# A change to a kernel

A Trainium2 kernel in raw Bass. Each change is traced through the code before it is run; then its result is given, and at the end why.

## The inputs

From the reference program:

~~~python
D_MODEL = 1024
BATCH = 1
SEQ = 1024
DEPTH = 1
DEC_BATCH = 1
DEC_SEQ = 32
PAST_LEN = 1024
CHUNK = 64
SSM_WIDTH = D_MODEL // 2
SSM_GROUP_CH = 16
SSM_GROUPS = SSM_WIDTH // SSM_GROUP_CH
SSM_STATE = 64
POOL_WIDTH = D_MODEL // 2
POOL_WINDOWS = (2, 4, 8, 16)
POOL_GROUPS = len(POOL_WINDOWS)
POOL_GROUP_CH = POOL_WIDTH // POOL_GROUPS
POOL_OUT_CH = D_MODEL // POOL_GROUPS
POOL_HIST = max(POOL_WINDOWS) - 1
IN_WIDTH = SSM_WIDTH + POOL_WIDTH + 2 * D_MODEL
D_FF = -(-8 * D_MODEL // (3 * 256)) * 256
RMS_EPS = 1e-6
A_RE_MAX = -1e-4
kernel_name = "s5_pool_gated_hybrid_stream_step"
~~~

The reference program's inputs, by name, type and shape:

~~~text
x_prompt: float32 [1, 1024, 1024]
x_sample: float32 [1, 32, 1024]
state_ssm_re: float32 [1, 1, 32, 64]
state_ssm_im: float32 [1, 1, 32, 64]
state_pool: float32 [1, 1, 15, 512]
g_mix: float32 [1, 1024]
w_in: float32 [1, 1024, 3072]
ssm_a_re: float32 [1, 32, 64]
ssm_a_im: float32 [1, 32, 64]
ssm_log_dt: float32 [1, 32]
ssm_b_re: float32 [1, 32, 64, 16]
ssm_b_im: float32 [1, 32, 64, 16]
ssm_c_re: float32 [1, 32, 16, 64]
ssm_c_im: float32 [1, 32, 16, 64]
ssm_d: float32 [1, 32, 16]
w_glu_a: float32 [1, 512, 1024]
w_glu_b: float32 [1, 512, 1024]
pool_w: float32 [1, 4, 128, 256]
pool_scale: float32 [1, 1024]
w_out: float32 [1, 1024, 1024]
g_ffn: float32 [1, 1024]
w_ffn_gate: float32 [1, 1024, 2816]
w_ffn_up: float32 [1, 1024, 2816]
w_ffn_down: float32 [1, 2816, 1024]
g_final: float32 [1024]
~~~

## The kernel

This version passes the check below. Parts that the changes do not touch are left out, as marked.

~~~python
from contextlib import ExitStack
import numpy as np
import concourse.bass as bass
from concourse import mybir
from concourse.alu_op_type import AluOpType as ALU
F32 = mybir.dt.float32
F32R = mybir.dt.float32r
I32 = mybir.dt.int32
ACT = mybir.ActivationFunctionType
ds = bass.ds
P = 128
D = 1024
SEQ, DEC = 1024, 32
T = SEQ + DEC
KD = D // P
BLK = T // 3
TT = -(-T // P)
W_SSM = W_POOL = D // 2
KS = W_SSM // P
G, H, NS = 32, 16, 64
PAIRS = G // 2
L = 8
NC = T // L
NCP = SEQ // L
NCG = NC + 1
SLOTS = NCG + 1
SEG, STEPS = 8, NCP // 8
WINDOWS = (2, 4, 8, 16)
HIST = 15
FF = 2816
FCH = FF // P // 2
EPS = 1e-6
XT_SLOTS = 4
SLAB = 8 * P
GELU_C = 2.0 * 0.7978845608028654
GELU_S = 0.044715 ** 0.5
TWO_PI = (6.28125, 0.0019350051879882812, 3.019916050561733e-07)
LN2 = (0.693359375, -2.12194440e-4)
EXP_POLY = [1.0 / 5040, 1.0 / 720, 1.0 / 120, 1.0 / 24, 1.0 / 6, 0.5, 1.0]
MAGIC = 12582912.0
S_GATE, T_GATE = 4, 4
S_POOL, T_POOL = 12, 12
S_GLU, T_GLU = 28, 32
S_OUT, T_OUT = 36, 48
S_FFN, T_FFN = 44, 56
S_DOWN, T_DOWN = 48, 60
T_LAST = T_DOWN + 8
HALF = T // 2
HB = HALF // 2
KH = KD // 2
PIECE = KH * P
N_LOOP = (FCH - 3) // 2
B11, T1, T2, B21, T3, B22, T4 = range(7)
S_COPY, P5_COPY, U2_COPY, U3_COPY = 1, 2, 3, 4
C11, C22, C12, C21 = 1, 2, 3, 4
CHUNKS = ((0, 384), (384, 384), (768, 288))
def hybrid_layer(nc, t_in, t_out):
    ctx = ExitStack()
    with ctx:
        def sb(name, shape, dt=F32, stack=ctx):
            return stack.enter_context(nc.sbuf_tensor(name, shape, dt))
        def overlay(*tensors):
            with ExitStack() as stack:
                return [sb(n, s, d, stack) for n, s, d in tensors]
        def sem(name):
            return ctx.enter_context(nc.semaphore(name))
        ident = sb("ident", [P, P])
        ones = sb("ones", [P, P])
        inv_count = sb("inv_count", [P, 4, 16])
        gains = sb("gains", [P, 4, KD])
        stage = sb("stage", [P, 2, SLAB])
        w_hi = sb("w_hi", [P, 2, SLAB], F32R)
        w_lo = sb("w_lo", [P, 2, SLAB], F32R)
        rstd_row = sb("rstd_row", [P, T])
        ss = sb("ss", [P, 4, TT])
        a8pow = sb("a8pow", [P, 2, STEPS, PAIRS])
        neg_a = sb("neg_a", [P, 2, PAIRS])
        pool_hist = sb("pool_hist", [P, 4, HIST])
        d_skip = sb("d_skip", [2 * H, PAIRS])
        eye2 = sb("eye2", [2 * H, H])
        out_state = sb("out_state", [P, 2, 2, PAIRS])
        zeros = sb("zeros", [P, 16])
        state0 = sb("state0", [P, 2, PAIRS])
        head = sb("head", [P, 16])
        base = ExitStack()
        x_hi = sb("x_hi", [P, KD, T], F32R, base)
        x_lo = sb("x_lo", [P, KD, T], F32R, base)
        U, S, TO, CA, W, UT, pl_hi, pl_lo, gate_t = overlay(
            ("U", [P, G, NCG], F32),
            ("S", [P, 2, PAIRS, SLOTS], F32),
            ("TO", [P, G, P], F32),
            ("CA", [P, 2, PAIRS, (L + 1) * H], F32),
            ("W", [P, 2, PAIRS, P], F32),
# ... lines 94 to 97 left out
        _, WT = overlay(("pad1", [P, G * NCG], F32), ("WT", [P, 2, PAIRS, P], F32))
# ... lines 99 to 123 left out
        _, YT = overlay(("pad9", [P, q_space], F32), ("YT", [P, KS, L, NCG], F32))
# ... lines 125 to 143 left out
        _, raw_a = overlay(("pad22", [P, lo_at], F32), ("raw_a", [P, 18, HALF], F32))
        _, low_a = overlay(("pad27", [P, lo_at], F32), ("low_a", [P, 18, HALF], F32R))
# ... lines 146 to 154 left out
        psum = ctx.enter_context(nc.psum_tensor("psum", [P, 8, 512], F32))
        bank_a, bank_b, aux = psum[:, 0:3, :], psum[:, 3:6, :], psum[:, 6:8, :]
        A3, B3 = bank_a[:, :, 0:BLK], bank_b[:, :, 0:BLK]
        def gate_at(n):
            return (gate0, gate1)[n][:, :] if n < 2 else gate_s[:, n % 2, :]
        def at_tile(buf, n):
            return buf[:, n, :] if isinstance(n, int) else buf[:, ds(n, 1), :].rearrange("p a t -> p (a t)")
        def last_bank(i):
            c = CHUNKS[i // KD][1]
            return (bank_a if i % 6 < 3 else bank_b)[:, i % 3, 0:c]
        def chunk(buf, i):
            c0, c = CHUNKS[i // KD]
            return buf[:, i % KD, c0:c0 + c]
        def sq_slot(i):
            b, n = i // KD, i % KD
            j = n - 3 if n > 5 else (5 * b + n - 1) % 3
            return sq_five[:, j, 0:CHUNKS[b][1]]
        def sq_adds(b):
            return KD - 1 + 5 * b
        def halves(buf_a, buf_b, j):
            if j == T4:
                return [(buf_a[:, 16:18, :], 0), (buf_b[:, 8:10, :], 2)]
            if j in (T3, B22):
                return [(buf_b[:, 4 * (j - T3):4 * (j - T3) + 4, :], 0)]
            return [(buf_a[:, 4 * j:4 * j + 4, :], 0)]
        def op_tile(j, k):
            ap, k0 = [h for h in halves(low_a, low_b, j) if h[1] <= k][-1]
            return op_hi[:, 4 * j + k, :], ap[:, k - k0, :]
        def raw_tile(j, k):
            ap, k0 = [h for h in halves(raw_a, raw_b, j) if h[1] <= k][-1]
            return ap[:, k - k0, :]
        def couple(q):
            return psum[:, 2 * q:2 * q + 2, 0:HB]
        def b2(ap):
            return ap.rearrange("p (b t) -> p b t", b=2)
# ... lines 190 to 196 left out
        def raw_piece(st, m, h):
            return pairs_at[st][:, m, h * PIECE:(h + 1) * PIECE]
        def product_raw(st, i):
            return (raw_piece(st, 0, 0), sum1[:, :], sum2, raw_piece(st, 0, 1), raw_piece(st, 0, 0), raw_piece(st, 0, 1),
                    raw_piece(st, 1, 1))[i]
        def quarter(q):
            return {C11: (0, 0), C12: (0, 1), C21: (1, 0), C22: (1, 1)}[q]
        def at_quarter(buf, q):
            m, h = quarter(q)
            return buf[:, m, h * HALF:(h + 1) * HALF]
        def fb(i, par):
            return 36 * i + (14 + 18 * par)
        def pb(i, par):
            return 44 * i + (14 + 22 * par)
        def gate_pair(i, par):
            return 4 * i + (2 + 2 * par)
        FB_END, PB_END = fb(N_LOOP, 0), pb(N_LOOP, 0)
        UP_END = 2 * FCH - 3
        def b3(ap):
            return ap.rearrange("p (b t) -> p b t", b=3)
# ... lines 217 to 246 left out
        ss_turned, hg_hi_ready, hg_lo_ready, sq_ready, sq_used = (
            sem("ss_turned"), sem("hg_hi_ready"), sem("hg_lo_ready"), sem("sq_ready"), sem("sq_used"))
        fs_ready, fh_ready, f_hi_ready, f_lo_ready = (
            sem("fs_ready"), sem("fh_ready"), sem("f_hi_ready"), sem("f_lo_ready"))
        norm_ready, t1_ready, t2_ready, t3_ready, t4_ready = (
            sem("norm_ready"), sem("t1_ready"), sem("t2_ready"), sem("t3_ready"), sem("t4_ready"))
        op_hi_ready, op_lo_ready = sem("op_hi_ready"), sem("op_lo_ready")
        pair_in, sums_ready = [sem("pair_in0"), sem("pair_in1")], sem("sums_ready")
        piece_hi, piece_lo = sem("piece_hi"), sem("piece_lo")
# ... lines 256 to 270 left out
        u_dram = nc.dram_tensor("u_scratch", [W_SSM, L, NCG], F32).ap()
        y_dram = nc.dram_tensor("y_scratch", [W_SSM, L, NCG], F32).ap()
        gate_dram = nc.dram_tensor("gate_scratch", [D, T], F32).ap()
        mp_dram = nc.dram_tensor("mp_scratch", [D, T], F32).ap()
        x_p, x_s = t_in["x_prompt"][0], t_in["x_sample"][0]
        def tok(tt):
            return min(P, T - tt * P)
        def slab3(slot):
            return stage[:, slot, :].rearrange("p (k n) -> p k n", n=P)
        def spill_mp(sp, g):
            for r in range(2):
                n = 2 * g + r
                sp.wait_ge(evac_done, T_POOL + 5 * g + 4 + r)
                sp.dma_start(mp_dram[n * P:(n + 1) * P, :], gate_t[:, r, :]).then_inc(mp_out[r], 16)
        block = ctx.enter_context(nc.Block())
        @block.sync
        def _(sp):
            def slab(s, slot, pieces):
                if not (isinstance(s, int) and s < 2):
                    sp.wait_ge(lo_ready, s - 1)
                for i, (dst, src) in enumerate(pieces):
                    sp.dma_start(dst, src).then_inc(stage_in[slot], 16)
            def load_xs(k):
                sp.dma_start(xs[:, k, :], xT[k * P:(k + 1) * P, :]).then_inc(xs_in[k], 16)
# ... lines 295 to 323 left out
            def gate_slab(n):
                c0 = 2 * W_SSM + n * P
                slab(S_GATE + n, n % 2, [(slab3(n % 2), w_in[:, :, c0:c0 + P])])
            def spill_gate(n):
                sp.wait_ge(gs_sig, n + 1)
                sp.dma_start(gate_dram[n * P:(n + 1) * P, :], gate_at(n)).then_inc(gate_out[n % 2], 16)
# ... lines 330 to 358 left out
            def pool_slab(g, i):
                c0 = W_SSM + g * P if i == 0 else 2 * W_SSM + D + (2 * g + i - 1) * P
                slab(S_POOL + 4 * g + i, i % 2, [(slab3(i % 2), w_in[:, :, c0:c0 + P])])
            def pool_w_slab(g):
                slab(S_POOL + 4 * g + 3, 1, [(stage[:, 1, 0:2 * P], pool_w[g])])
            def glu_slab(n):
                half = slab3(n % 2)
                slab(S_GLU + n, n % 2, [(half[:, 0:4], w_a[:, :, n * P:(n + 1) * P]),
                                        (half[:, 4:8], w_b[:, :, n * P:(n + 1) * P])])
# ... lines 368 to 414 left out
            def load_pair(st, w, f):
                for m in range(2):
                    sp.dma_start(pairs_at[st][:, m, :].rearrange("p (k n) -> p k n", n=P),
                                 w[:, :, ds(f * P + m * P, P)]).then_inc(pair_in[st], 16)
            def load_down(st, f):
                for r in range(2):
                    sp.dma_start(pairs_at[st][:, r, :].rearrange("p (k n) -> p k n", n=4 * P),
                                 w_d[:, ds(f, 2), r * 4 * P:(r + 1) * 4 * P]).then_inc(pair_in[st], 16)
# ... lines 423 to 457 left out
        def _(pe):
# ... lines 459 to 472 left out
            ALL = [(k * P, k) for k in range(KD)]
# ... lines 474 to 526 left out
            def pool_group(g):
                s0, t0 = 4 * g + S_POOL, 5 * g + T_POOL
                odd, even = (bank_b, bank_a) if g % 2 else (bank_a, bank_b)
                pe.wait_ge(lo_ready, s0 + 1)
                tile(t0, odd, 0, ALL, x_hi, x_lo)
                pe.wait_ge(lo_ready, s0 + 2)
                tile(t0 + 1, even, 1, ALL, x_hi, x_lo)
                pe.wait_ge(lo_ready, s0 + 3)
                tile(t0 + 2, odd, 0, ALL, x_hi, x_lo)
                pe.wait_ge(lo_ready, s0 + 4)
                pe.wait_ge(pooled_lo, g + 1)
                hi, lo = pl_hi[:, :].unsqueeze(1), pl_lo[:, :].unsqueeze(1)
                tile(t0 + 3, even, 1, [(0, 0)], hi, lo)
                tile(t0 + 4, odd, 1, [(P, 0)], hi, lo)
            def turn_v():
                pe.wait_ge(u_in, 16 * L)
# ... lines 543 to 607 left out
            for r, banks in enumerate((bank_a, bank_b)):
                pe.wait_ge(lo_ready, S_FFN + 3 + r)
                tile(T_FFN + 2 + r, banks, r, ALL, hg_hi, hg_lo)
            def down_first(n, r):
                if n % 4 == 0 and r == 0:
                    pe.wait_ge(lo_ready, S_DOWN + 1 + n // 4)
                if r == 0:
                    pe.wait_ge(evac_done, T_DOWN + n - 1)
                col = (4 * r + n % 4) * P
                for step, (w, x) in enumerate(((w_hi, f_hi), (w_hi, f_lo), (w_lo, f_hi))):
                    for b in range(3):
                        mm = pe.matmul((bank_b if n % 2 else bank_a)[:, b, 0:BLK], w[:, n // 4, col:col + P],
                                       x[:, r, b * BLK:(b + 1) * BLK], start=(r == 0 and step == 0),
                                       stop=(r == 1 and step == 2))
                if r:
                    mm.then_inc(tile_done, 1)
            def product(j, slot, q, first):
                out = couple(q)
                for k in range(KH):
                    hi, lo = op_tile(j, k)
                    for step, (w, x) in enumerate(((w_hi4, hi), (w_hi4, lo), (w_lo4, hi))):
                        for b in range(2):
                            mm = pe.matmul(out[:, b, :], w[:, slot, k * P:(k + 1) * P], x[:, b * HB:(b + 1) * HB],
                                           start=(first and k == 0 and step == 0), stop=(k == KH - 1 and step == 2),
                                           skip_group_check=True)
                mm.then_inc(prod_done, 1)
            def pair(p, f, s0, banks, free, fresh=False):
                qa, qb, qc = banks
                for i, j in enumerate((B11, T1, T2, B21, T3, B22, T4)):
                    if i in free:
                        pe.wait_ge(*free[i])
                    pe.wait_ge(piece_lo, f + i + 1)
                    if fresh:
                        pe.wait_ge(op_lo_ready, i + 1)
                    if i == 2:
                        pe.wait_ge(copied, 4 * p + S_COPY)
                    if i == 4:
                        pe.wait_ge(copied, 4 * p + U2_COPY)
                    if i == 6:
                        pe.wait_ge(copied, 4 * p + U3_COPY)
                    product(j, (s0 + i) % 4, (qb, qc, qb, qa, qb, qc, qb)[i], i in (0, 1, 3))
            def down(p, f, s0, d, n):
                if n == 0:
                    pe.wait_ge(c_taken, 4 * p + C11)
                elif n == 1:
                    pe.wait_ge(c_taken, 4 * p + C21)
                else:
                    pe.wait_ge(down_added, 8 * d + (n - 1))
                if n % 4 == 0:
                    pe.wait_ge(piece_lo, f + n // 2 + 2)
                for r in range(2):
                    slot = (s0 + 2 * (n // 4) + r) % 4
                    for step, (w, x) in enumerate(((w_hi4, f_hi), (w_hi4, f_lo), (w_lo4, f_hi))):
                        for b in range(3):
                            mm = pe.matmul((bank_b if n % 2 else bank_a)[:, b, 0:BLK], w[:, slot, (n % 4) * P:(n % 4 + 1) * P],
                                           x[:, r, b * BLK:(b + 1) * BLK], start=(r == 0 and step == 0),
                                           stop=(r == 1 and step == 2))
                mm.then_inc(prod_done, 1)
            pe.wait_ge(f_lo_ready, 1)
            for n in range(2):
                down_first(n, 0)
            pe.wait_ge(f_lo_ready, 2)
            for n in range(2):
                down_first(n, 1)
            for n in range(2, KD):
                for r in range(2):
                    down_first(n, r)
# ... lines 675 to 743 left out
        def _(act):
# ... lines 745 to 749 left out
            def landed(s):
                return 16 * (s // 2 + 1) + (64 if s >= S_OUT else 16 * ((s - S_GLU) // 2 + 1) if s >= S_GLU else 0)
            def half(s, h):
                act.wait_ge((second_in if h else stage_in)[s], 16)
                cols = slice(h * SLAB // 2, (h + 1) * SLAB // 2)
                act.activation(w_hi[:, s, cols], stage[:, s, cols], ACT.Copy).then_inc(hi_ready if h else first_half, 1)
            def take_hi(k):
                act.wait_ge(xs_in[k], 16)
                act.activation(x_hi[:, k, :], xs[:, k, :], ACT.Copy, scale=gains[:, 0, k:k + 1]).then_inc(x_hi_ready, 1)
            def square(tt):
                act.wait_ge(x_in[tt], 16)
                row = x_t[0:tok(tt), tt % XT_SLOTS, :]
                act.activation(row, row, ACT.Square, accum_out=ss[0:tok(tt), 0, tt:tt + 1]).then_inc(x_squared, 1)
# ... lines 763 to 795 left out
            def root(n):
                act.wait_ge(ms_ready, n)
                act.activation(ss[:, 1, :], ss[:, 0, :], ACT.Sqrt).then_inc(root_ready, 1)
# ... lines 799 to 804 left out
            def gate(n):
                act.wait_ge(evac_done, T_GATE + n + 1)
                act.activation(gate_at(n), gate_at(n), ACT.Sigmoid).then_inc(gs_sig, 1)
            def split_gate(n):
                split(S_GATE + n, n % 2, landed(S_GATE + n), T_GATE + n - 1)
# ... lines 810 to 825 left out
            def sigmoid_p(g, r):
                act.wait_ge(evac_done, 5 * g + T_POOL + 2 + r)
                act.activation(gate_t[:, r, :], gate_t[:, r, :], ACT.Sigmoid).then_inc(gp_sig, 1)
            act.wait_ge(gate_out[1], 16)
# ... lines 830 to 839 left out
            for n in (6, 7):
                split(S_POOL + n - (KD - 2), n % 2, landed(S_POOL + n - (KD - 2)), T_POOL + n - (KD - 1))
                gate(n)
            def stack_states():
# ... lines 844 to 856 left out
            def gelu(pair):
                for n in pair:
                    act.wait_ge(yt_in[n], 16)
                    if n >= 2:
                        act.wait_ge(y_val, n - 1)
                    act.activation(ge_a[:, n % 2, :], YT[:, n].rearrange("p j c -> p (j c)"), ACT.Square,
                                   scale=GELU_S).then_inc(y_sq, 1)
                for n in pair:
                    act.wait_ge(y_arg, n + 1)
                    act.activation(ge_b[:, n % 2, :], ge_a[:, n % 2, :], ACT.Sigmoid, scale=GELU_C).then_inc(y_sig, 1)
                for n in pair:
                    act.wait_ge(y_val, n + 1)
                    act.activation(y_hi[:, n, :], ge_c[:, n % 2, :], ACT.Copy).then_inc(y_hi_ready, 1)
# ... lines 870 to 875 left out
            for g in range(4):
                s0, t0 = 4 * g + S_POOL, 5 * g + T_POOL
                split(s0 + 2, 0, landed(s0 + 2), t0 + 1)
                if g == 1:
                    stack_states()
# ... lines 881 to 883 left out
                act.dma_start(t_out["pool"][:, 1, g, :], UP[:, T + HIST:T + 2 * HIST]).then_inc(pool_out, 16)
                split(s0 + 3, 1, landed(s0 + 3), t0 + 2, cols=2 * P)
                sigmoid_p(g, 0)
                if g == 2:
                    gelu((0, 1))
                split(s0 + 4, 0, landed(s0 + 4), t0 + 3)
                sigmoid_p(g, 1)
                split(s0 + 5, 1, landed(s0 + 5), t0 + 5)
                if g == 1:
                    take_y()
# ... lines 894 to 900 left out
            def squares(n, i0, src):
                if n >= 3:
                    act.wait_ge(sq_used, i0 + n - 2)
                act.activation(sq[:, n % 2, :] if n else sq_sum[:, :], src, ACT.Square).then_inc(sq_ready, 1)
# ... lines 905 to 909 left out
            def sig_f(t_gate):
                act.wait_ge(evac_done, t_gate + 1)
                act.activation(f_s[:, :], f_g[:, :], ACT.Sigmoid).then_inc(fs_ready, 1)
            def hi_f(r, count, to=f_hi):
                act.wait_ge(fh_ready, count)
                act.activation(to[:, r, :], f_h[:, :], ACT.Copy).then_inc(f_hi_ready, 1)
# ... lines 916 to 923 left out
            hi_f(1, 2)
            def op_high(j):
                if j in (B11, B21, B22):
                    act.wait_ge(norm_ready, {B11: KD // 2, B21: KD, B22: KD}[j])
                else:
                    act.wait_ge(*{T1: (t1_ready, 1), T2: (t2_ready, 1), T3: (t3_ready, 1), T4: (t4_ready, 2)}[j])
                for raw, k in halves(raw_a, raw_b, j):
                    ins = act.activation(op_hi[:, 4 * j + k:4 * j + k + raw.shape[1], :], raw, ACT.Copy)
                ins.then_inc(op_hi_ready, 1)
            def high(st, i, slot, done, sums=None, arrived=None):
                if arrived is not None:
# ... lines 935 to 939 left out
            SUMS = {1: 1, 2: 2, 4: 3, 5: 4}
            def pair_high(st, i, slot, done, p, arrived=None):
                high(st, i, slot, done, 4 * p + SUMS[i] if i in SUMS else None, arrived)
            def down_high(st, j, slot, done, arrived=None):
                if arrived is not None:
                    act.wait_ge(pair_in[st], arrived)
                act.wait_ge(prod_done, done)
                act.activation(w_hi4[:, slot % 4, :], raw_piece(st, j // 2, j % 2), ACT.Copy).then_inc(piece_hi, 1)
            def keep(to, q, done):
                act.wait_ge(prod_done, done)
                act.activation(b2(to), couple(q), ACT.Copy).then_inc(copied, 1)
            def sig_q(q, c, p):
                act.wait_ge(c_taken, 4 * p + q)
                act.wait_ge(sig_used, 4 * c + (q - 1))
                act.activation(part_g, at_quarter(gs, q), ACT.Sigmoid).then_inc(sig_ready, 1)
            def hi_q(q, c, p, to=f_hi):
                if q == C21:
                    act.wait_ge(c_taken, 4 * p + C21)
                else:
                    act.wait_ge(q_ready, 3 * c + q)
                act.activation(at_quarter(to, q), at_quarter(gs, q), ACT.Copy).then_inc(q_hi, 1)
            def gate_first(p, f0, st, s0, b, banks):
                qa, qb, qc = banks
                keep(part_s, qb, b + 1)
                pair_high(st, 4, s0 + 4, (prod_done, b + 1), p)
                keep(part_5, qc, b + 2)
                pair_high(st, 5, s0 + 5, (prod_done, b + 2), p)
                keep(part_u, qb, b + 3)
                pair_high(st, 6, s0 + 6, (prod_done, b + 3), p)
            def keep_gate_u3(p, qb, b):
                act.wait_ge(c_taken, 4 * p + C11)
                keep(part_s, qb, b + 5)
            def up_first(p, st, s0, b, banks, c):
                gate_first(p, None, st, s0, b, banks)
            act.wait_ge(tile_done, T_FFN + 4)
            op_high(B11)
            op_high(T1)
            pair_high(1, 0, 0, (tile_done, T_DOWN + 4), 0, 32)
            pair_high(1, 1, 1, (tile_done, T_DOWN + 4), 0)
            for j in (T2, B21, T3, B22):
                op_high(j)
            pair_high(1, 2, 2, (tile_done, T_DOWN + 8), 0)
            pair_high(1, 3, 3, (tile_done, T_DOWN + 8), 0)
            op_high(T4)
            gate_first(0, 0, 1, 0, 0, (1, 3, 0))
            pair_high(0, 0, 3, (prod_done, 4), 1, 32)
            keep_gate_u3(0, 3, 0)
            sig_q(C11, 0, 0)
            pair_high(0, 1, 4, (prod_done, 5), 1)
            sig_q(C22, 0, 0)
            pair_high(0, 2, 5, (prod_done, 6), 1)
            pair_high(0, 3, 6, (prod_done, 7), 1)
            sig_q(C12, 0, 0)
            sig_q(C21, 0, 0)
            def up_phase(p, st, s0, b, banks, c, coming, to=f_hi):
                qa, qb, qc = banks
                gate_first(p, None, st, s0, b, banks)
                coming(0)
                hi_q(C11, c, p, to)
                act.wait_ge(sig_used, 4 * c + 4)
                keep(part_g, qb, b + 5)
                coming(1)
                hi_q(C22, c, p, to)
                coming(2)
                hi_q(C12, c, p, to)
                coming(3)
                hi_q(C21, c, p, to)
            up_phase(1, 0, 3, 7, (0, 1, 3), 0,
                     lambda j: pair_high(1, j, 14 + j, (prod_done, 11 + j), 2, None if j else 64))
            with act.Fori(0, N_LOOP) as i:
                for par in range(2):
                    p, s0, b = gate_pair(i, par), (14 + 18 * par) % 4, pb(i, par)
                    c = 2 * i + (1 + par)
                    st = 1 - par
# ... lines 1014 to 1049 left out
            def chunk_root(b):
                act.wait_ge(ms_ready, 3 + b)
                cols = slice(3 * b, 3 * b + 3)
                act.activation(ss[:, 1, cols], ss[:, 0, cols], ACT.Sqrt).then_inc(root_ready, 1)
# ... lines 1054 to 1064 left out
                    chunk_root(b - 1)
            chunk_root(2)
        @block.gpsimd
        def _(pool):
            def lo(s, slot, cols=SLAB, hi=w_hi, to=w_lo):
                pool.wait_ge(hi_ready, s + 1)
                pool.tensor_tensor(to[:, slot, 0:cols], stage[:, slot, 0:cols], hi[:, slot, 0:cols],
                                   ALU.subtract).then_inc(lo_ready, 1)
            for s in range(8):
                lo(s, s % 2)
            pool.wait_ge(wt_ready, 1)
            pool.wait_ge(gate_out[0], 16)
            pool.memset(TO[:, :, :], 0.0).then_inc(to_zero, 1)
            for s in range(8, S_GLU):
                lo(s, s % 2, 2 * P if s >= S_POOL and s % 4 == 3 else SLAB)
            with pool.Fori(0, (S_OUT + 2 - S_GLU) // 2) as i:
                for r in range(2):
                    lo(2 * i + (S_GLU + r), r)
            for n in range(KD):
                lo(S_OUT + n + 2, n % 2)
                if n:
                    pool.wait_ge(sq_ready, n + 1)
                    if n >= 2:
                        pool.wait_ge(sq_used, n - 1)
                    pool.tensor_tensor(sq_sum[:, :], sq_sum[:, :], sq[:, n % 2, :], ALU.add).then_inc(sq_used, 1)
            for s in range(S_FFN + 2, S_DOWN + 2):
                lo(s, s % 2)
            def t_sum(j, a, b, ready):
                for (out, k), in zip(halves(raw_a, raw_b, j)):
                    n = out.shape[1]
                    ins = pool.tensor_tensor(out, halves(raw_a, raw_b, a)[0][0][:, k:k + n, :],
                                             halves(raw_a, raw_b, b)[0][0][:, k:k + n, :], ALU.subtract)
                    ins.then_inc(ready, 1)
            pool.wait_ge(t1_ready, 1)
            pool.wait_ge(norm_ready, KD)
            t_sum(T3, B22, T3, t3_ready)
            pool.wait_ge(t2_ready, 1)
            t_sum(T4, B21, T2, t4_ready)
            def low(st, i, slot, count):
                pool.wait_ge(piece_hi, count)
                pool.tensor_tensor(w_lo4[:, slot % 4, :], product_raw(st, i), w_hi4[:, slot % 4, :],
                                   ALU.subtract).then_inc(piece_lo, 1)
            def pair_low(st, s0, f, p, arrived):
                a11, a12, a21, a22 = [raw_piece(st, m, h) for m in range(2) for h in range(2)]
                pool.wait_ge(pair_in[st], arrived)
                pool.tensor_tensor(sum1[:, :], a21, a22, ALU.add).then_inc(sums_ready, 1)
                pool.wait_ge(sums_ready, 4 * p + 1)
                pool.tensor_tensor(sum2, sum1[:, :], a11, ALU.subtract).then_inc(sums_ready, 1)
                low(st, 0, s0, f + 1)
                pool.wait_ge(sums_ready, 4 * p + 2)
                pool.wait_ge(piece_lo, f + 1)
                pool.tensor_tensor(a11, a11, a21, ALU.subtract).then_inc(sums_ready, 1)
                for i in (1, 2, 3):
                    low(st, i, s0 + i, f + i + 1)
                pool.wait_ge(piece_lo, f + 4)
                pool.tensor_tensor(a12, a12, sum2, ALU.subtract).then_inc(sums_ready, 1)
                pool.wait_ge(sums_ready, 4 * p + 4)
                for i in (4, 5, 6):
                    low(st, i, s0 + i, f + i + 1)
                pool.wait_ge(piece_lo, f + 7)
            def down_low(st, s0, f):
                for j in range(4):
                    pool.wait_ge(piece_hi, f + j + 1)
                    pool.tensor_tensor(w_lo4[:, (s0 + j) % 4, :], raw_piece(st, j // 2, j % 2), w_hi4[:, (s0 + j) % 4, :],
                                       ALU.subtract).then_inc(piece_lo, 1)
            pair_low(1, 0, 0, 0, 32)
            pair_low(0, 3, 7, 1, 32)
# ... lines 1132 to 1151 left out
        def _(dve):
            steps = [0]
            def then(ins):
                steps[0] += 1
                ins.then_inc(dve_step, 1)
                dve.wait_ge(dve_step, steps[0])
            def tt_(out, a, b, op):
                return dve.tensor_tensor(out, a, b, op)
            MUL, ADD, SUB = ALU.mult, ALU.add, ALU.subtract
# ... lines 1161 to 1208 left out
            def scale_u(n):
                dve.wait_ge(evac_done, n + 1)
                tt_(UT[:, n, :, :], UT[:, n, :, :], rstd_u[:, :, :], MUL).then_inc(u_scaled, 1)
# ... lines 1212 to 1249 left out
            def bc_h(ap):
                return ap.unsqueeze(2).to_broadcast([P, PAIRS, H])
            dve.wait_ge(bc_in, 32)
            t1, t2 = [tmp_a[:, i * PAIRS * H:(i + 1) * PAIRS * H].rearrange("p (q h) -> p q h", h=H) for i in range(2)]
            cmul(BB[:, 0], BB[:, 1], bc_h(q[13]), bc_h(q[14]), b_raw[:, 0], b_raw[:, 1], t1, t2)
            for comp in range(2):
                for g2 in range(2):
                    half = slice(64 * g2, 64 * g2 + 64)
                    dve.tensor_copy(BD[half, comp, :, 16 * g2:16 * g2 + 16], BB[half, comp])
            def powers(tab, n, t1, t2):
                k = 1
                while k < n:
                    last = [tab[:, c, k - 1, :].unsqueeze(1).to_broadcast([P, k, PAIRS]) for c in range(2)]
                    cmul(tab[:, 0, k:2 * k, :], tab[:, 1, k:2 * k, :], tab[:, 0, 0:k, :], tab[:, 1, 0:k, :],
                         last[0], last[1], t1[:, 0:k, :], t2[:, 0:k, :])
                    k *= 2
            tp1, tp2 = pt[:, 14:22, :], pt[:, 22:30, :]
            powers(PW[:, :, 1:L + 1, :], L, tp1, tp2)
            dve.wait_ge(x_squared, TT)
            inverse_root(1, ss[:, 0, :], diag)
            def scale_all_u():
                take_rows(1, bank_b)
                dve.tensor_copy(rstd_u[:, :, 0:NCP], rstd_row[:, 0:SEQ].rearrange("p (c j) -> p j c", j=L))
                dve.memset(rstd_u[:, :, NCP:NCP + 1], 0.0)
                dve.memset(UT[:, :, :, NCP:NCP + 1], 0.0)
                then(dve.tensor_copy(rstd_u[:, :, NCP + 1:NCG], rstd_row[:, SEQ:T].rearrange("p (c j) -> p j c", j=L)))
                for n in range(KS):
                    scale_u(n)
                dve.wait_ge(u_scaled, KS)
            def gate(n):
                dve.wait_ge(tile_done, T_GATE + n + 1)
                if n >= 2:
                    dve.wait_ge(gate_out[n % 2], 16 * (n // 2))
                tt_(b3(gate_at(n)), bank3(T_GATE + n), b3(rstd_row[:, :]), MUL).then_inc(evac_done, 1)
            def bank3(t):
                return B3 if t % 2 else A3
            def take_pool(g):
                t0 = 5 * g + T_POOL
                banks = bank_b if t0 % 2 else bank_a
                if g == 0:
                    for q in gate_out:
                        dve.wait_ge(q, 16 * 4)
                    dve.wait_ge(inv_in, 64)
                    then(dve.memset(UP[:, 0:HIST], 0.0))
                else:
                    dve.wait_ge(pool_out, 32 * g)
                then(dve.tensor_copy(UP[:, HIST + SEQ:2 * HIST + SEQ], pool_hist[:, g, :]))
                dve.wait_ge(tile_done, t0 + 1)
                tt_(UP[:, HIST:HIST + 2 * BLK].rearrange("p (b t) -> p b t", b=2), banks[:, 0:2, 0:BLK],
                    rstd_row[:, 0:2 * BLK].rearrange("p (b t) -> p b t", b=2), MUL)
                tt_(UP[:, HIST + 2 * BLK:HIST + SEQ], banks[:, 2, 0:BLK - DEC], rstd_row[:, 2 * BLK:SEQ], MUL)
                tt_(UP[:, 2 * HIST + SEQ:], banks[:, 2, BLK - DEC:BLK], rstd_row[:, SEQ:], MUL).then_inc(evac_done, 1)
                dve.wait_ge(evac_done, t0 + 1)
                src, dst = UP, sum_a
                for k in range(g + 1):
                    sh = 1 << k
                    lo_i = 2 * sh - 1
                    then(tt_(dst[:, lo_i:], src[:, lo_i:], src[:, lo_i - sh:T + 2 * HIST - sh], ADD))
                    src, dst = dst, (sum_b if dst is sum_a else sum_a)
                w = WINDOWS[g]
                dve.scalar_tensor_tensor(dst[:, 0:SEQ], src[:, HIST:HIST + SEQ], 1.0 / w, UP[:, HIST:HIST + SEQ], MUL, SUB)
                dve.scalar_tensor_tensor(dst[:, SEQ:T], src[:, 2 * HIST + SEQ:], 1.0 / w, UP[:, 2 * HIST + SEQ:], MUL, SUB)
                then(tt_(head[:, :], src[:, HIST:HIST + 16], inv_count[:, g, :], MUL))
                tt_(dst[:, 0:16], head[:, :], UP[:, HIST:HIST + 16], SUB).then_inc(pooled_ready, 1)
                dve.wait_ge(pooled_hi, g + 1)
                tt_(pl_lo[:, :], dst[:, 0:T], pl_hi[:, :], SUB).then_inc(pooled_lo, 1)
            big = [P, PAIRS, L + 1, H]
            def big_of(t):
                return t[:, 0:PAIRS * 9 * H].rearrange("p (q k h) -> p q k h", q=PAIRS, h=H)
            pw = [PW[:, c].rearrange("p k q -> p q k").unsqueeze(3).to_broadcast(big) for c in range(2)]
            ct = [CT[:, c].unsqueeze(2).to_broadcast(big) for c in range(2)]
            ca = [CA[:, c].rearrange("p q (k h) -> p q k h", h=H) for c in range(2)]
            tt_(big_of(tmp_a), ct[0], pw[0], MUL)
            then(tt_(big_of(tmp_b), ct[1], pw[1], MUL))
            then(tt_(ca[0], big_of(tmp_a), big_of(tmp_b), SUB))
            scale_all_u()
            gate(0)
            tt_(big_of(tmp_a), ct[0], pw[1], MUL)
            then(tt_(big_of(tmp_b), ct[1], pw[0], MUL))
            dve.scalar_tensor_tensor(CA[:, 1].rearrange("p q c -> p (q c)"), tmp_a[:, :], -1.0, tmp_b[:, :], MUL,
                                     SUB).then_inc(ca_ready, 1)
            mid = [P, PAIRS, L, H]
            def mid_of(t):
                return t[:, 0:PAIRS * L * H].rearrange("p (q k h) -> p q k h", q=PAIRS, h=H)
            pw = [PW[:, c, 0:L, :].rearrange("p k q -> p q k").unsqueeze(3).to_broadcast(mid) for c in range(2)]
            bb = [BB[:, c].unsqueeze(2).to_broadcast(mid) for c in range(2)]
# ... lines 1336 to 1358 left out
            def mark(ins):
                steps[0] += 1
                ins.then_inc(dve_step, 1)
                return steps[0]
# ... lines 1363 to 1365 left out
                def f(ap):
                    return ap.rearrange("p (c q s) -> p c q s", c=2, q=PAIRS) if len(shape) == 4 else \
                        ap.rearrange("p (c q) -> p c q", c=2)
                def bc(ap, like):
                    return ap.unsqueeze(2).to_broadcast(like) if len(shape) == 4 else ap
# ... lines 1371 to 1382 left out
            def scan_steps(i0, i1, scratch=(sc_a, sc_b)):
                for i in range(i0, i1):
                    advance(both[:, :, :, :, i], both[:, :, :, :, i - 1], 0, scratch)
            def scan_ends(s0, s1):
                for s in range(s0, s1):
                    advance(both[:, :, :, s, STEPS - 1], both[:, :, :, s - 1, STEPS - 1], STEPS - 1)
            def scan_sample():
                for k in range(NCP + 2, SLOTS):
                    advance(S[:, :, :, k], S[:, :, :, k - 1], 0)
            FILLS = ((0, 6), (6, 5), (11, 5))
            def scan_fill(c, parts):
                for q0, w in parts:
                    shape = [P, w, SEG - 1, STEPS - 1]
                    n = w * (SEG - 1) * (STEPS - 1)
                    end = [x[:, q0:q0 + w, 0:SEG - 1, STEPS - 1].unsqueeze(3).to_broadcast(shape) for x in seg]
                    apw = [a8pow[:, k, 0:STEPS - 1, q0:q0 + w].rearrange("p i q -> p q i").unsqueeze(2).to_broadcast(shape)
                           for k in range(2)]
                    u1 = sc_a[:, 0:n].rearrange("p (q s i) -> p q s i", q=w, s=SEG - 1)
                    u2 = sc_b[:, 0:n].rearrange("p (q s i) -> p q s i", q=w, s=SEG - 1)
                    dst = seg[c][:, q0:q0 + w, 1:SEG, 0:STEPS - 1]
                    tt_(u1, end[0], apw[c], MUL)
                    then(tt_(u2, end[1], apw[1 - c], MUL))
                    then(tt_(sc_a[:, 0:n], sc_a[:, 0:n], sc_b[:, 0:n], SUB if c == 0 else ADD))
                    if q0 == 11:
                        tt_(dst, dst, u1, ADD).then_inc(s_ready, 1)
                        dve.wait_ge(s_ready, c + 1)
                    else:
                        then(tt_(dst, dst, u1, ADD))
# ... lines 1411 to 1423 left out
            scan_steps(13, STEPS)
            scan_ends(1, SEG)
            scan_sample()
            def gelu(pair):
                for n in pair:
                    y = YT[:, n].rearrange("p j c -> p (j c)")
                    dve.wait_ge(y_sq, n + 1)
                    dve.scalar_tensor_tensor(ge_a[:, n % 2, :], ge_a[:, n % 2, :], 1.0, y, ADD, MUL).then_inc(y_arg, 1)
                for n in pair:
                    dve.wait_ge(y_sig, n + 1)
                    if n >= 2:
                        dve.wait_ge(y_hi_ready, n - 1)
                    s = ge_b[:, n % 2, :].rearrange("p (j c) -> p j c", c=NCG)
                    c = ge_c[:, n % 2, :]
                    tt_(c[:, 0:SEQ].rearrange("p (c j) -> p j c", j=L), YT[:, n, :, 0:NCP], s[:, :, 0:NCP], MUL)
                    tt_(c[:, SEQ:T].rearrange("p (c j) -> p j c", j=L), YT[:, n, :, NCP + 1:], s[:, :, NCP + 1:],
                        MUL).then_inc(y_val, 1)
                for n in pair:
                    dve.wait_ge(y_hi_ready, n + 1)
                    tt_(y_lo[:, n, :], ge_c[:, n % 2, :], y_hi[:, n, :], SUB).then_inc(y_lo_ready, 1)
            def pool_gate(g, r):
                t = 5 * g + T_POOL + 1 + r
                dve.wait_ge(tile_done, t + 1)
                if g:
                    dve.wait_ge(mp_out[r], 16 * g)
                tt_(b3(gate_t[:, r, :]), bank3(t), b3(rstd_row[:, :]), MUL).then_inc(evac_done, 1)
            def pool_last(g, r):
                t = 5 * g + T_POOL + 3 + r
                dve.wait_ge(gp_sig, 2 * g + r + 1)
                dve.wait_ge(tile_done, t + 1)
                dve.scalar_tensor_tensor(b3(gate_t[:, r, :]), bank3(t), gains[:, 3, 2 * g + r:2 * g + r + 1],
                                         b3(gate_t[:, r, :]), MUL, MUL).then_inc(evac_done, 1)
            for g in range(4):
                take_pool(g)
                pool_gate(g, 0)
                if g == 0:
                    scan_fill(0, FILLS[:1])
                if g == 2:
                    gelu((0, 1))
                pool_gate(g, 1)
                for r in range(2):
                    pool_last(g, r)
                if g == 0:
                    scan_fill(0, FILLS[1:])
                    scan_fill(1, FILLS)
                if g == 2:
                    gelu((2, 3))
            def merge(n, m, r):
                dve.wait_ge(tile_done, n * 2 + (T_GLU + 1))
                if not (isinstance(n, int) and n == 0):
                    dve.wait_ge(merged_ready, n)
                dve.wait_ge(gate_in[r], m * 16 + 16)
                tt_(b3(glu_a[:, :]), A3, b3(sig_s[:, r, :]), MUL).then_inc(evac_done, 1)
                dve.wait_ge(evac_done, n * 2 + (T_GLU + 1))
                dve.wait_ge(b_sig, n + 1)
                tt_(glu_a[:, :], glu_a[:, :], glu_b[:, :], MUL).then_inc(evac_done, 1)
                dve.wait_ge(evac_done, n * 2 + (T_GLU + 2))
                dve.wait_ge(mp_in[r], m * 16 + 16)
                tt_(at_tile(merged, n), glu_a[:, :], pool_t[:, r, :], ADD).then_inc(merged_ready, 1)
                dve.wait_ge(m_hi_ready, n + 1)
                tt_(at_tile(x_lo, n), at_tile(merged, n), at_tile(x_hi, n), SUB).then_inc(m_lo_ready, 1)
            for r in range(2):
                merge(r, 0, r)
            with dve.Fori(1, 4) as m:
                for r in range(2):
                    merge(2 * m + r, m, r)
            for n in range(KD):
                dve.wait_ge(tile_done, T_OUT + n + 1)
                dve.wait_ge(xt_in[n], 16)
                tt_(b3(hT[:, n, :]), B3 if n % 2 else A3, b3(hT[:, n, :]), ADD).then_inc(evac_done, 1)
                dve.wait_ge(hg_hi_ready, n + 1)
                dve.scalar_tensor_tensor(hg_lo[:, n, :], hT[:, n, :], gains[:, 1, n:n + 1], hg_hi[:, n, :], MUL,
                                         SUB).then_inc(hg_lo_ready, 1)
            dve.wait_ge(ss_turned, 1)
            inverse_root(2, aux[:, 0, 0:TT], diag2)
            take_rows(2, bank_a)
            def hidden_gate(r):
                dve.wait_ge(tile_done, T_FFN + 2 * r + 1)
                tt_(b3(f_g[:, :]), A3, b3(rstd_row[:, :]), MUL).then_inc(evac_done, 1)
            def hidden_silu(r):
                dve.wait_ge(evac_done, T_FFN + 2 * r + 1)
                dve.wait_ge(fs_ready, r + 1)
                then(tt_(f_g[:, :], f_g[:, :], f_s[:, :], MUL))
            def hidden_up(r):
                dve.wait_ge(tile_done, T_FFN + 2 * r + 2)
                tt_(b3(f_u[:, :]), B3, b3(rstd_row[:, :]), MUL).then_inc(evac_done, 1)
                dve.wait_ge(evac_done, T_FFN + 2 * r + 2)
                tt_(f_h[:, :], f_g[:, :], f_u[:, :], MUL).then_inc(fh_ready, 1)
            def hidden_lo(r):
                dve.wait_ge(f_hi_ready, r + 1)
                tt_(f_lo[:, r, :], f_h[:, :], f_hi[:, r, :], SUB).then_inc(f_lo_ready, 1)
            def norm(k):
                for h in range(2):
                    j = ((B11, T3), (B21, B22))[k // KH][h]
                    cols = slice(h * HALF, (h + 1) * HALF)
                    ins = dve.scalar_tensor_tensor(raw_tile(j, k % KH), hT[:, k, cols], gains[:, 1, k:k + 1], rstd_row[:, cols],
                                                   MUL, MUL)
                ins.then_inc(norm_ready, 1)
            def op_low(j):
                dve.wait_ge(op_hi_ready, j + 1)
                for (raw, k), (low, _) in zip(halves(raw_a, raw_b, j), halves(low_a, low_b, j)):
                    ins = tt_(low, raw, op_hi[:, 4 * j + k:4 * j + k + raw.shape[1], :], SUB)
                ins.then_inc(op_lo_ready, 1)
            def whole(j):
                return halves(raw_a, raw_b, j)[0][0]
            def add_first(n):
                dve.wait_ge(tile_done, T_DOWN + n + 1)
                tt_(b3(hT[:, n, :]), B3 if n % 2 else A3, b3(hT[:, n, :]), ADD).then_inc(evac_done, 1)
            def add_down(b, n):
                dve.wait_ge(prod_done, b + 8 + n)
                tt_(b3(hT[:, n, :]), B3 if n % 2 else A3, b3(hT[:, n, :]), ADD).then_inc(down_added, 1)
            def mul_q(q, c):
                dve.wait_ge(sig_ready, 4 * c + q)
                tt_(at_quarter(gs, q), at_quarter(gs, q), part_g, MUL).then_inc(sig_used, 1)
            def gate_take(p, b, banks, c):
                qa, qb, qc = banks
                dve.wait_ge(prod_done, b + 4)
                dve.wait_ge(copied, 4 * p + S_COPY)
                tt_(b2(at_quarter(gs, C11)), couple(qa), b2(part_s), ADD).then_inc(c_taken, 1)
                dve.wait_ge(copied, 4 * p + U3_COPY)
                tt_(at_quarter(gs, C22), part_s, part_5, ADD).then_inc(c_taken, 1)
                mul_q(C11, c)
                dve.wait_ge(prod_done, b + 6)
                tt_(b2(at_quarter(gs, C12)), couple(qc), b2(part_u), ADD).then_inc(c_taken, 1)
                mul_q(C22, c)
                dve.wait_ge(prod_done, b + 7)
                dve.tensor_copy(b2(at_quarter(gs, C21)), couple(qb)).then_inc(c_taken, 1)
                mul_q(C12, c)
                mul_q(C21, c)
            def times(q, c, x, p):
                dve.wait_ge(c_taken, 4 * p + q)
                tt_(at_quarter(gs, q), at_quarter(gs, q), x, MUL).then_inc(q_ready, 1)
            def low_q(q, c, to):
                dve.wait_ge(q_hi, 4 * c + q)
                tt_(at_quarter(to, q), at_quarter(gs, q), at_quarter(f_hi if to is f_lo else f2_hi, q), SUB).then_inc(q_lo, 1)
# ... lines 1559 to 1574 left out
                tt_(b2(at_quarter(gs, C21)), couple(qb), b2(at_quarter(gs, C21)), MUL).then_inc(c_taken, 1)
                dve.wait_ge(c_taken, 4 * p + C21)
                low_q(C12, c, to)
                low_q(C21, c, to)
            def add_last(i):
                dve.wait_ge(tile_done, T_LAST + i + 1)
                tt_(chunk(hT, i), last_bank(i), chunk(hT, i), ADD).then_inc(evac_done, 1)
            def chunk_rstd(b):
                dve.wait_ge(ss_turned, 2 + b)
                inverse_root(3 + b, aux[:, 0, 3 * b:3 * b + 3], diag3, slice(3 * b, 3 * b + 3))
            def scale_last(i):
                c = CHUNKS[i // KD][1]
                dve.wait_ge(row_ready, 3 + i // KD)
                dve.wait_ge(evac_done, T_LAST + i + 1)
                dve.wait_ge(sq_ready, KD + i + 1)
                dve.scalar_tensor_tensor(chunk(hT, i), chunk(hT, i), gains[:, 2, i % KD:i % KD + 1], aux[:, 1, 0:c], MUL,
                                         MUL).then_inc(y_scaled, 1)
            hidden_gate(0)
            for k in (0, 1):
                norm(k)
            hidden_silu(0)
            for k in (2, 3):
                norm(k)
            hidden_up(0)
            dve.wait_ge(norm_ready, 4)
            tt_(whole(T1), whole(T3), whole(B11), SUB).then_inc(t1_ready, 1)
            hidden_lo(0)
            norm(4)
            norm(5)
            hidden_gate(1)
            norm(6)
            norm(7)
            hidden_silu(1)
            dve.wait_ge(norm_ready, KD)
            dve.wait_ge(t1_ready, 1)
            tt_(whole(T2), whole(B22), whole(T1), SUB).then_inc(t2_ready, 1)
            hidden_up(1)
            hidden_lo(1)
            for n in range(3):
                add_first(n)
            op_low(B11)
            add_first(3)
            op_low(T1)
            add_first(4)
            op_low(T2)
            add_first(5)
            op_low(B21)
            add_first(6)
            add_first(7)
            op_low(T3)
            op_low(B22)
            op_low(T4)
            gate_take(0, 0, (1, 3, 0), 0)
            up_take(1, 7, (0, 1, 3), 0)
            with dve.Fori(0, N_LOOP) as i:
                for par in range(2):
                    p, b, c = gate_pair(i, par), pb(i, par), 2 * i + (1 + par)
                    gate_take(p, b, (0, 2, 3), c)
                    for n in range(KD):
                        add_down(b, n)
                    up_take(p + 1, b + 15, (2, 3, 0), c)
            gate_take(UP_END - 1, PB_END, (0, 2, 3), FCH - 2)
            up_take(UP_END, PB_END + 7, (2, 1, 0), FCH - 2, f2_lo)
            for i in range(3 * KD):
                n, b = i % KD, i // KD
                add_last(i)
                if b and n == 0:
                    chunk_rstd(b - 1)
                if b and n >= 3:
                    for m in ((0, 1), (2, 3), (4, 5), (6, 7), ())[n - 3]:
                        scale_last(KD * (b - 1) + m)
            chunk_rstd(2)
            for n in range(KD):
                scale_last(2 * KD + n)
INPUTS = ["x_prompt", "x_sample", "state_ssm_re", "state_ssm_im", "state_pool", "g_mix", "w_in", "ssm_a_re", "ssm_a_im",
          "ssm_log_dt", "ssm_b_re", "ssm_b_im", "ssm_c_re", "ssm_c_im", "ssm_d", "w_glu_a", "w_glu_b", "pool_w",
          "pool_scale", "w_out", "g_ffn", "w_ffn_gate", "w_ffn_up", "w_ffn_down", "g_final"]
OUTPUTS = {"y": (D, T), "states": (P, 2, 2, PAIRS), "pool": (P, 2, 4, HIST)}
def kernel(**inputs):
    import concourse.bacc as bacc
    from concourse.bass_utils import run_bass_kernel_spmd
    arrays = {name: np.ascontiguousarray(inputs[name]) for name in INPUTS}
    arrays["c_ident"] = np.eye(P, dtype=np.float32)
# ... lines 1658 to 1663 left out
    def by_state(a):
        return a.reshape(PAIRS, 2, NS, -1).transpose(1, 2, 0, 3).reshape(P, PAIRS, -1)
# ... lines 1666 to 1676 left out
    t_in = {n: nc.dram_tensor(f"in_{n}", a.shape, F32, kind="ExternalInput").ap() for n, a in arrays.items()}
    t_out = {n: nc.dram_tensor(f"out_{n}", s, F32, kind="ExternalOutput").ap() for n, s in OUTPUTS.items()}
# ... lines 1679 to 1685 left out
~~~

## The check

Each version is built for the chip and then run in the instruction-level simulator with its race detector on. The run must end, and the outputs must be finite and agree with the reference within bounds. A version can fail by a data race, a semaphore race, a deadlock, NaN or inf, wrong values, a read of memory that it has not written, or a refusal by the build. The simulator fills memory that was never written with NaN and refuses most reads of bytes that still belong to an earlier tile.

## Change 1, to the kernel above

~~~diff
--- before.py
+++ after.py
@@ -51,6 +51,7 @@
 PIECE = KH * P
 N_LOOP = (FCH - 3) // 2
 B11, T1, T2, B21, T3, B22, T4 = range(7)
+MADE = (B11, T1, B21, T2, T3, B22, T4)
 S_COPY, P5_COPY, U2_COPY, U3_COPY = 1, 2, 3, 4
 C11, C22, C12, C21 = 1, 2, 3, 4
 CHUNKS = ((0, 384), (384, 384), (768, 288))
@@ -638,7 +639,7 @@
                         pe.wait_ge(*free[i])
                     pe.wait_ge(piece_lo, f + i + 1)
                     if fresh:
-                        pe.wait_ge(op_lo_ready, i + 1)
+                        pe.wait_ge(op_lo_ready, MADE.index(j) + 1)
                     if i == 2:
                         pe.wait_ge(copied, 4 * p + S_COPY)
                     if i == 4:
@@ -972,12 +973,12 @@
             def up_first(p, st, s0, b, banks, c):
                 gate_first(p, None, st, s0, b, banks)
             act.wait_ge(tile_done, T_FFN + 4)
-            op_high(B11)
-            op_high(T1)
+            for j in (B11, T1, B21, T2):
+                op_high(j)
             pair_high(1, 0, 0, (tile_done, T_DOWN + 4), 0, 32)
             pair_high(1, 1, 1, (tile_done, T_DOWN + 4), 0)
-            for j in (T2, B21, T3, B22):
-                op_high(j)
+            op_high(T3)
+            op_high(B22)
             pair_high(1, 2, 2, (tile_done, T_DOWN + 8), 0)
             pair_high(1, 3, 3, (tile_done, T_DOWN + 8), 0)
             op_high(T4)
@@ -1095,6 +1096,7 @@
                     ins = pool.tensor_tensor(out, halves(raw_a, raw_b, a)[0][0][:, k:k + n, :],
                                              halves(raw_a, raw_b, b)[0][0][:, k:k + n, :], ALU.subtract)
                     ins.then_inc(ready, 1)
+            pool.wait_ge(f_lo_ready, 2)
             pool.wait_ge(t1_ready, 1)
             pool.wait_ge(norm_ready, KD)
             t_sum(T3, B22, T3, t3_ready)
@@ -1283,7 +1285,7 @@
                 tt_(b3(gate_at(n)), bank3(T_GATE + n), b3(rstd_row[:, :]), MUL).then_inc(evac_done, 1)
             def bank3(t):
                 return B3 if t % 2 else A3
-            def take_pool(g):
+            def take_up(g):
                 t0 = 5 * g + T_POOL
                 banks = bank_b if t0 % 2 else bank_a
                 if g == 0:
@@ -1299,6 +1301,8 @@
                     rstd_row[:, 0:2 * BLK].rearrange("p (b t) -> p b t", b=2), MUL)
                 tt_(UP[:, HIST + 2 * BLK:HIST + SEQ], banks[:, 2, 0:BLK - DEC], rstd_row[:, 2 * BLK:SEQ], MUL)
                 tt_(UP[:, 2 * HIST + SEQ:], banks[:, 2, BLK - DEC:BLK], rstd_row[:, SEQ:], MUL).then_inc(evac_done, 1)
+            def pool_sums(g):
+                t0 = 5 * g + T_POOL
                 dve.wait_ge(evac_done, t0 + 1)
                 src, dst = UP, sum_a
                 for k in range(g + 1):
@@ -1454,7 +1458,9 @@
                 dve.scalar_tensor_tensor(b3(gate_t[:, r, :]), bank3(t), gains[:, 3, 2 * g + r:2 * g + r + 1],
                                          b3(gate_t[:, r, :]), MUL, MUL).then_inc(evac_done, 1)
             for g in range(4):
-                take_pool(g)
+                if g != 1:
+                    take_up(g)
+                pool_sums(g)
                 pool_gate(g, 0)
                 if g == 0:
                     scan_fill(0, FILLS[:1])
@@ -1465,7 +1471,9 @@
                     pool_last(g, r)
                 if g == 0:
                     scan_fill(0, FILLS[1:])
-                    scan_fill(1, FILLS)
+                    scan_fill(1, FILLS[:1])
+                    take_up(1)
+                    scan_fill(1, FILLS[1:])
                 if g == 2:
                     gelu((2, 3))
             def merge(n, m, r):
@@ -1520,7 +1528,11 @@
                                                    MUL, MUL)
                 ins.then_inc(norm_ready, 1)
             def op_low(j):
-                dve.wait_ge(op_hi_ready, j + 1)
+                dve.wait_ge(op_hi_ready, MADE.index(j) + 1)
+                if j in (B21, T2):
+                    dve.wait_ge(t4_ready, 2)
+                if j == B22:
+                    dve.wait_ge(t3_ready, 1)
                 for (raw, k), (low, _) in zip(halves(raw_a, raw_b, j), halves(low_a, low_b, j)):
                     ins = tt_(low, raw, op_hi[:, 4 * j + k:4 * j + k + raw.shape[1], :], SUB)
                 ins.then_inc(op_lo_ready, 1)
@@ -1605,23 +1617,24 @@
             norm(6)
             norm(7)
             hidden_silu(1)
+            hidden_up(1)
+            hidden_lo(1)
             dve.wait_ge(norm_ready, KD)
             dve.wait_ge(t1_ready, 1)
             tt_(whole(T2), whole(B22), whole(T1), SUB).then_inc(t2_ready, 1)
-            hidden_up(1)
-            hidden_lo(1)
-            for n in range(3):
-                add_first(n)
+            add_first(0)
             op_low(B11)
+            add_first(1)
+            add_first(2)
+            op_low(T1)
             add_first(3)
-            op_low(T1)
+            op_low(B21)
             add_first(4)
             op_low(T2)
             add_first(5)
-            op_low(B21)
             add_first(6)
+            op_low(T3)
             add_first(7)
-            op_low(T3)
             op_low(B22)
             op_low(T4)
             gate_take(0, 0, (1, 3, 0), 0)
~~~

### Trace

1. The diff in order.
 - `MADE = (B11, T1, B21, T2, T3, B22, T4)`: a new Python tuple holding 0, 1, 3, 2, 4, 5, 6.
 - PE `pair`, fresh case: the wait on `op_lo_ready` becomes `MADE.index(j) + 1`.
 - ACT: `op_high` for B21 and T2 moves ahead of `pair_high(1, 0..1)`; B21 now precedes T2. T3 and B22 keep their place.
 - GpSimd: `pool.wait_ge(f_lo_ready, 2)` goes before the T3 and T4 sums.
 - DVE: `take_pool` is split into `take_up` and `pool_sums`. `take_up(1)` moves into the g = 0 tail, between two parts of `scan_fill(1, ...)`. It touches UP, bank_b, `pool_out`, `tile_done` and `evac_done`.
 - DVE `op_low`: waits by `MADE`, plus `t4_ready` 2 for B21 and T2, and `t3_ready` 1 for B22.
 - DVE tail: `hidden_up(1)`, `hidden_lo(1)` go before the T2 sum; `add_first` and `op_low` are interleaved anew.

2. Do the counts still name the right piece? ACT issues `op_high` as B11, T1, B21, T2, T3, B22, T4, so `op_hi_ready` reaches 1 to 7 in that order. `MADE.index` gives B11 0, T1 1, B21 2, T2 3, T3 4, B22 5, T4 6. DVE calls `op_low` as B11, T1, B21, T2, T3, B22, T4, the same sequence. On PE, i = 2 (T2) waits 4 and i = 3 (B21) waits 3, already met. T3, B22, T4 wait 5, 6, 7. Each wait names its own piece on every trip. `t4_ready` gets two increments because `halves` of T4 has two parts, and the wait is for 2; T3 has one part and its wait is for 1.

3. Is anything overwritten early? `raw_a` and `low_a` are both placed after a pad of `lo_at`, so `op_low` on those pieces overwrites its raw source.
 - The GpSimd sum `t_sum(T4, B21, T2, t4_ready)` reads B21 and T2. In the old order `pair_high(1, 1, ...)` waited for sums made after `t_sum`, and so held T2 and B21 back. The move drops that cover, and `if j in (B21, T2): dve.wait_ge(t4_ready, 2)` replaces it.
 - `t_sum(T3, B22, T3, t3_ready)` reads B22; the new `t3_ready` wait covers `op_low(B22)`, whether or not `raw_b` and `low_b` coincide.
 - T3 itself is guarded by `op_high(T3)`, which waits `t3_ready`.

4. B11 and T1 have DVE readers. `whole(T1)` reads B11, and DVE waits `t1_ready` before the T2 sum, which precedes `op_low(B11)`. The T2 sum reads T1 and B22. Before `op_low(T1)` stands `add_first(2)`, needing `tile_done` 63. PE's `down_first(2, 0)` waits `evac_done` 61, raised by `add_first(0)` behind the T2 sum on the in-order DVE queue; the Trainium skill calls that queue strict FIFO. By then the T2 sum is finished. B22's overwrite comes later still.

5. Can the FFN part deadlock?
 - GpSimd waits `f_lo_ready` 2, raised by `hidden_lo(1)`. That needs `f_hi_ready` 2 from `hi_f(1, 2)`, ahead of every `op_high`, and `hidden_up(1)`, which needs tile T_FFN + 3 = 59. PE needs `lo_ready` S_FFN + 4 = 48 there; GpSimd's loop to s = 49 stands before the new wait. Closed.
 - GpSimd then waits `t2_ready`, raised after `hidden_lo(1)` with no GpSimd dependence. Closed.
 - DVE `op_low(B21)` waits `t4_ready` 2 and `op_hi_ready` 3; ACT reaches that count before any `pair_high`. T2 needs 4, likewise.
 - ACT `pair_high(1, 0)` needs `tile_done` 64. `down_first(3)` waits `evac_done` 62, `add_first(1)`. DVE gets there after `op_low(B11)` with `op_hi_ready` 1. Closed.
 - `add_first(4)` needs tile 64 done: PE needs `lo_ready` 50 and `evac_done` 63, the latter from `add_first(2)`. Closed.
 - `pair_high(1, 2)` wants `tile_done` 68; n = 7 waits `evac_done` 66, `add_first(5)`, before which DVE needs T2's `op_hi_ready` 4. Closed.
 - `op_low(T3)` precedes `add_first(7)` and wants `op_hi_ready` 5, which ACT gives after `pair_high(1, 1)`, not after `pair_high(1, 2)`. That piece needs `sums_ready` from `pair_low(1, ...)`, which is after the T sums and after `low(1, 0)`. No cycle.
 - `op_low(T4)` wants count 7, after `pair_high(1, 3)`, needing `tile_done` 68 only, reached once `add_first(5)` has run. Closed.

6. What is written earlier than before? `op_high(B21)` and `op_high(T2)` now write `op_hi` tiles 12 to 15 and 8 to 11 before `tile_done` 64. T2 waits `t2_ready`, behind `hidden_lo(1)`. B21 waits only `norm_ready` 8, after ACT's `hi_f(1, 2)` and `tile_done` T_FFN + 4 = 60. If `op_hi` shared bytes with `f_h`, `hidden_lo(1)` could still be reading there. The placement of `op_hi` is in left-out lines. The printed wait at `act.wait_ge(tile_done, T_FFN + 4)` frees what PE's hidden tiles read, but the rest cannot be settled; no fault follows from a printed line.

7. `take_up(1)`: can its waits be met at the new place?
 - `pool_out` 32 needs both group 0 DMAs. One is printed on ACT in iteration g = 0 before `split(s0 + 3)`; the other lines there are left out. Both were already needed at the same count.
 - `tile_done` 18 needs tile 17. PE `pool_group(1)` waits `lo_ready` 17, slab 16, whose high part is ACT's `split(16, ...)` in g = 0.
 - Bank: for g = 1 `odd` is bank_b, and t0 = 17 is odd, so `take_up` reads bank_b. Its previous tenant was tile 15, evacuated by `pool_last(0, 0)`.

8. Could PE need the scan's end (`s_ready` 2) before tile 17? `scan_fill(1, FILLS[1:])` now follows `take_up(1)`, so that would hang. PE's order between groups is left out. ACT's printed order helps: in g = 1, `split(s0 + 2, 0, ..., t0 + 1)` with argument 18 comes before `stack_states()`, and `take_y()` follows `split(s0 + 5, ..., t0 + 5)` with argument 22. With those arguments being tile counts, as the name pattern suggests, the state-derived outputs are drained after group 1's tiles. A PE pass over them before tile 17 would have had to sit unread in PSUM. The printed lines point to tile 17 not depending on the scan.

9. Is UP intact? `pool_sums(0)` read UP before; its last reader increments `pooled_ready`, and DVE then waits `pooled_hi` 1. `pool_sums(1)` starts with `dve.wait_ge(evac_done, 18)`, matched by `take_up(1)`'s increment after 16 and 17 from `pool_last`. Between them `scan_fill(1, ...)` writes `sc_a`, `sc_b` and S. At most 6·7·15 = 630 elements per scratch are used. Whether they share bytes with UP lies in left-out lines. `pool_sums` uses no name local to `take_up` except `t0`, which it recomputes.

10. Does the bank go early? PE may now refill bank_b with tile 19 after `evac_done` 18; the three reads of bank_b precede that increment on the in-order DVE, and the increment is on the last. `evac_done` keeps its sequence: 16, 17, 18, then `pool_gate(1, 0)` 19. For g = 2 and 3 `take_up` then `pool_sums` equals the old function.

11. Weighing. Counts, in-place overwrites and wait chains close on printed lines. The riskiest access is `op_low(B21)` over raw bytes GpSimd still reads, closed by `dve.wait_ge(t4_ready, 2)`. What remains open is overlay placement for `op_hi` and the scan scratch, plus PE's hidden order. The forecast is a pass.

Verdict before the run: it passes the check (chance of passing: 82 in 100).

### Result

The version passed the check. It also gave the right result on a Trainium2 chip.

## Why change 1 passed

A near version failed with a data race:

~~~text
RaceCondition: Single-core race (core 0)
WRITE(low_a) without proper synchronization with prior op READ(raw_a) which is Pool instruction #65, but this WRITE is only synchronized with Pool instructions through #62.
Prior Instruction I-7046 :  PL TensorTensor wait:S[t2_ready]>=1 out=[dt.float32@raw_a_set+8448:[[9504, 128], [1, 1056]]] in=[dt.float32@raw_a_set+6336:[[9504, 128], [1, 1056]], dt.float32@raw_a_set+4224:[[9504, 128], [1, 1056]]] op=AluOpType.subtract  update:S[t4_ready]++1
[cut]
~~~

From that version to this one:

~~~diff
--- before.py
+++ after.py
@@ -1530,4 +1530,8 @@
             def op_low(j):
                 dve.wait_ge(op_hi_ready, MADE.index(j) + 1)
+                if j in (B21, T2):
+                    dve.wait_ge(t4_ready, 2)
+                if j == B22:
+                    dve.wait_ge(t3_ready, 1)
                 for (raw, k), (low, _) in zip(halves(raw_a, raw_b, j), halves(low_a, low_b, j)):
                     ins = tt_(low, raw, op_hi[:, 4 * j + k:4 * j + k + raw.shape[1], :], SUB)
~~~

The easiest break is in place: `op_low` writes `low_a` over `raw_a`, both placed after a pad of `lo_at`, while Pool may still be reading the raw pieces for `t_sum(T4, B21, T2, t4_ready)`.

The near version's message shows that. The cited Pool instruction updates `t4_ready`. Its offsets divide by HALF = 528: 8448 is tile 16 (the first part of T4), 6336 is tile 12 (B21) and 4224 is tile 8 (T2). The message does not name the writer; likely `op_low(B21)`, which comes first.

There, `op_low(B21)` waited only for `op_hi_ready`. ACT's `op_high(B21)` waits for `norm_ready` and `op_high(T2)` for `t2_ready`, so neither count follows Pool's read.

In the kernel before the change, those `op_high` calls followed `pair_high(1, 1, ...)`. Its `sums_ready` count comes from Pool after both T sums; the body of `high` is partly left out, so that cover is likely. The reorder removed it.

`dve.wait_ge(t4_ready, 2)` restores the order. The value is 2 because `halves` splits T4 and each part increments once. The `t3_ready` wait names the T3 sum, which reads B22, but it adds no order: `op_low(B22)` already waits for `op_hi_ready` 6, and ACT raises that after `op_high(T3)`, which itself waits for `t3_ready`. No run shows a failure there.

The rule comes from the code and the message: a write over shared bytes must be ordered, by a wait or a chain of waits, after the other engine's last read.

The trace in hindsight. The forecast was right, and step 3 decided it: it named the lost cover and the `t4_ready` wait that replaces it. One detail in step 5 is false. "That piece needs `sums_ready` from `pair_low(1, ...)`, which is after the T sums and after `low(1, 0)`": `pair_high(1, 1)` has `SUMS[1]` = 1, and count 1 is raised by the `sum1` add, before `low(st, 0, s0, f + 1)`. There is still no cycle.

Step 8 rested on a guess about the arguments of `split` and PE's hidden order. Steps 6 and 9 left the placement of `op_hi` and of the scan scratch open, and step 3's reading of `high` used left-out lines. The pass settles, in the checker, the open doubts of 6, 8 and 9.

To carry over. When a reorder lets a piece be overwritten in place earlier, list every other engine that still reads the raw bytes and check for a wait on that engine's last read. A wait on the copy made from those bytes does not by itself cover those reads; it does so only where the copy is itself ordered after them.
